# A change to a kernel

A Trainium2 kernel in Tile for eight cores. Each change is traced through the code before it is run; then its result is given, and at the end why.

## The inputs

From the reference program:

~~~python
D_MODEL = 1024
BATCH = 1
SEQ = 1024
DEPTH = 1
GRID_W = 64
HEAD_DIM = 64
N_HEADS_DIL = 8
N_HEADS_NA = 8
WIDTH_DIL = N_HEADS_DIL * HEAD_DIM
WIDTH_NA = N_HEADS_NA * HEAD_DIM
DIL_PATTERNS = ((128, 1), (512, 4), (2048, 16))
QUERY_BLOCK = 64
NA_ROWS_MAX = 8
NA_COLS = 16
T5_BUCKETS = 32
T5_MAX_DISTANCE = 1024
D_FF = 2816
CONV_WIDTH = 3
RMS_EPS = 1e-6
IN_SPLITS = (WIDTH_DIL, WIDTH_DIL, WIDTH_DIL, WIDTH_NA, WIDTH_NA, WIDTH_NA, D_MODEL, D_MODEL)
IN_COLS = sum(IN_SPLITS)
kernel_name = "hybrid_dilated_neighbourhood_gated_encoder"
_drawn_inputs = setup_float32
def setup_float32(seed: int = 0) -> dict:
    key = jax.random.key(0)
    ks = jax.random.split(key, 20)
    f32 = jnp.float32
    nrm = lambda k, shape, s: (jax.random.normal(k, shape, f32) * s)
    return {
        "x": nrm(ks[0], (BATCH, SEQ, D_MODEL), 1.0),
        "c": nrm(ks[1], (BATCH, D_MODEL), 1.0),
        "w_ada": nrm(ks[2], (DEPTH, D_MODEL, 6 * D_MODEL), D_MODEL ** -0.5),
        "b_ada": nrm(ks[3], (DEPTH, 6 * D_MODEL), 0.02),
        "g_mix": 1.0 + nrm(ks[4], (DEPTH, D_MODEL), 0.02),
        "w_in": nrm(ks[5], (DEPTH, D_MODEL, IN_COLS), D_MODEL ** -0.5),
        "rel_bias": nrm(ks[6], (T5_BUCKETS, N_HEADS_DIL), 0.5),
        "na_rpb": nrm(ks[7], (DEPTH, N_HEADS_NA, 2 * NA_ROWS_MAX - 1, 2 * NA_COLS - 1), 0.5),
        "w_branch_dil": nrm(ks[8], (DEPTH, WIDTH_DIL, D_MODEL), WIDTH_DIL ** -0.5),
        "w_branch_na": nrm(ks[9], (DEPTH, WIDTH_NA, D_MODEL), WIDTH_NA ** -0.5),
        "w_out": nrm(ks[10], (DEPTH, D_MODEL, D_MODEL), D_MODEL ** -0.5),
        "g_ffn": 1.0 + nrm(ks[11], (DEPTH, D_MODEL), 0.02),
        "w_up": nrm(ks[12], (DEPTH, D_MODEL, 2 * D_FF), D_MODEL ** -0.5),
        "conv_w": nrm(ks[13], (DEPTH, CONV_WIDTH, 2 * D_FF), CONV_WIDTH ** -0.5),
        "conv_b": nrm(ks[14], (DEPTH, 2 * D_FF), 0.01),
        "w_down": nrm(ks[15], (DEPTH, D_FF, D_MODEL), D_FF ** -0.5),
        "g_final": 1.0 + nrm(ks[16], (D_MODEL,), 0.02),
    }
def setup_float32(seed=0):
    import zlib
    import numpy as np
    out = dict(_drawn_inputs(seed))
    spreads = {}
    factors = {'g_mix': 8.0, 'g_ffn': 4.053, 'conv_b': 21.502, 'g_final': 8.289}
    for name, (base, spread) in spreads.items():
        noise = np.random.default_rng([zlib.crc32(name.encode()), seed]).standard_normal(out[name].shape)
        drawn = base * np.exp(spread * noise) if base else spread * noise
        out[name] = __import__('jax').numpy.asarray(drawn.astype(out[name].dtype))
    for name, factor in factors.items():
        out[name] = (out[name] * factor).astype(out[name].dtype)
    return out
def setup_inputs():
    return {k: jnp.asarray(v).astype(jnp.bfloat16) for k, v in setup_float32(0).items()}
~~~

## The kernel

This version passes the check below. Parts that the changes do not touch are left out, as marked.

~~~python
import math
import numpy as np
import concourse.bass as bass
import concourse.tile as tile
from concourse import mybir
from concourse.libnrt import PhysicalAddress, get_dma_mask_from_physical, logical_to_physical_core_id
DT = mybir.dt
BF = DT.bfloat16
F32 = DT.float32
F32R = DT.float32r
ALU = mybir.AluOpType
AF = mybir.ActivationFunctionType
AX = mybir.AxisListType
ET = mybir.EngineType
GROUPS = [list(range(8))]
NEG = -1.0e30
EPS = 1e-6
def input_shard_spec():
    c8 = ("core_a", "core_b", "hbm")
    return {
        "rel_bias": (None, c8),
        "na_rpb": (None, c8, None, None),
    }
def _bucket(rel):
    rel = np.asarray(rel)
    n = 16
    max_exact = 8
    sign = np.where(rel > 0, n, 0)
    a = np.abs(rel)
    af = np.maximum(a, 1).astype(np.float32)
    large = max_exact + (
        np.log(af / np.float32(max_exact)) / np.float32(math.log(1024 / max_exact)) * np.float32(n - max_exact)
    ).astype(np.int32)
    large = np.minimum(large, n - 1)
    return sign + np.where(a < max_exact, a, large)
N1 = 128 + 383
N2 = 511
def _consts():
# ... lines 39 to 69 left out
    rm = np.zeros((128, 2, 12), np.float32)
    for qg in range(2):
        row = 8 * qg + qr
        start = np.clip(row - 4, 0, 8)
        kr = np.arange(12) + (0 if qg == 0 else 4)
        rm[:, qg] = np.where((kr[None] >= start[:, None]) & (kr[None] < start[:, None] + 8), 0.0, NEG)
    cm = np.zeros((128, 3, 32), np.float32)
    for i, (q0, k0) in enumerate(((0, 0), (16, 8), (48, 32))):
# ... lines 78 to 92 left out
def _ap(base, offset, dims):
    return bass.AP(tensor=base.tensor, offset=base.offset + offset, ap=dims)
def kernel(tc, ins, outs):
    nc = tc.nc
    V, A, G, P, S = nc.vector, nc.scalar, nc.gpsimd, nc.tensor, nc.sync
    out = outs[0]
    C = {k: nc.inline_tensor(v, name="cst_" + k) for k, v in _consts().items()}
# ... lines 100 to 113 left out
    with es:
        W = es.enter_context(tc.sbuf_pool(name="W", bufs=1))
        D = es.enter_context(tc.tile_pool(name="D", bufs=1, space=bass.MemoryType.DRAM))
        PS = es.enter_context(tc.psum_pool(name="PS", bufs=1))
        def psA(shape, dtype, name):
            return PS.tile(shape, dtype, name=name, tag="A", bufs=5)
        def psB(shape, dtype, name):
            return PS.tile(shape, dtype, name=name, tag="A", bufs=5)
        def psG(shape, dtype, name):
            return PS.tile(shape, dtype, name=name, tag="G", bufs=1)
        def psO(shape, dtype, name):
            return PS.tile(shape, dtype, name=name, tag="O", bufs=2)
        def send(cc, nloc, arm, r, d, o, i, rs, ls, mask=0xFFFF):
            dphys = logical_to_physical_core_id(arm.logical - r + d, 0, trn_type="TRN2")
            pa = PhysicalAddress.from_phys(dphys, node_id=arm.node_id_4)
            m = get_dma_mask_from_physical(arm.pa.phys, dphys) & mask
            cc.remote_dma(o, i, remote_sem=rs, local_sem=ls, pid=pa.pnc, routing_id=pa.rid, dma_engine_mask=m)
            if arm.logical < 8 and nloc is not None:
                nloc[r] += bin(m).count("1")
        def rsqrt(dst, v, n, name):
            sh = W.tile([128, n], DT.int32, name="sh" + name)
            V.tensor_scalar(sh[:], v.bitcast(DT.int32), 1, None, op0=ALU.logical_shift_right)
            y0 = W.tile([128, n], DT.int32, name="y0" + name)
            V.tensor_scalar(y0[:], sh[:], -1.0, float(0x5F3759DF), op0=ALU.mult, op1=ALU.add)
            vh = W.tile([128, n], F32, name="vh" + name)
            V.tensor_scalar(vh[:], v, -0.5, None, op0=ALU.mult)
            y = y0[:].bitcast(F32)
            w_ = W.tile([128, n], F32, name="w" + name)
# ... lines 142 to 146 left out
        epst = W.tile([128, 1], F32, name="epst")
        V.memset(epst[:], EPS)
        warm = W.tile([1, 4], F32, name="warm")
        A.activation(warm[:, 0:1], epst[0:1, :], AF.Tanh)
        def inv_rms(dst, parts, n):
            V.tensor_reduce(parts[:, n : n + 1], parts[:, 0:n], axis=AX.X, op=ALU.add)
            A.activation(dst[:], parts[:, n : n + 1], AF.Sqrt, scale=1.0 / 1024, bias=epst[:])
            V.reciprocal(dst[:], dst[:])
        ada1 = W.tile([128, 16], F32, name="ada1")
        ada2 = W.tile([128, 32], F32, name="ada2")
        oall = W.tile([128, 8, 128], BF, name="oall")
# ... lines 158 to 163 left out
        phA = tc.alloc_tile_pool(name="phA", bufs=1)
        vec = W.tile([24, 128], BF, name="vec")
        A.dma_start(out=vec[0:8, :], in_=ins["c"][0].rearrange("(k p) -> k p", p=128))
        cbf = W.tile([128, 888], BF, name="cbf")
# ... lines 168 to 170 left out
        wa1 = W.tile([128, 8, 256], BF, name="wa1", tag="wa")
# ... lines 172 to 176 left out
        badar = phA.tile([1, 768], BF, name="badar")
        S.dma_start(out=badar[:, 0:256], in_=ins["b_ada"][:, bass.ds(pid_s * 256, 256)])
        xt = W.tile([128, 8, 1024], BF, name="xt", tag="bwB")
# ... lines 180 to 183 left out
        relb = W.tile([34, 1], BF, name="relb")
        G.memset(relb[32:34, :], 1.0)
        rp0 = W.tile([24, 64], BF, name="rp0")
# ... lines 187 to 189 left out
        onehot = phA.tile([34, N1 + N2], BF, name="onehot", tag="tb")
        A.dma_start(out=onehot[:], in_=C["onehot"][:, :])
        rscr = D.tile([24, 64], BF, name="rscr")
        G.dma_start(out=rscr[:], in_=rp0[:])
        Zf = phA.tile([128, 1024], BF, name="Zf", tag="tc")
        wqb = phA.tile([128, 8, 384], BF, name="wqb", tag="td")
        cf32 = W.tile([128, 644], F32, name="cf32")
# ... lines 197 to 199 left out
        xown = W.tile([128, 1024], BF, name="xown")
        ones1 = W.tile([1, 2], BF, name="ones1")
        V.memset(ones1[:, 0:1], 1.0)
        V.memset(ones1[:, 1:2], 0.0)
        onesf = W.tile([128, 128], F32, name="onesf")
        V.memset(onesf[:], 1.0)
        def colvec(i, name):
            pv_ = psB([128, 8 * i], BF, "pv" + name)
            P.transpose(pv_[:], vec[0 : 8 * i, :], identb[0 : 8 * i, 0 : 8 * i])
            cv_ = W.tile([128, 8 * i], F32, name="cv" + name)
            V.tensor_copy(cv_[:], pv_[:])
            return cv_
        colc = colvec(1, "c")
        th = W.tile([128, 8], F32, name="th")
        A.activation(th[:], colc[:], AF.Tanh, scale=0.5)
        thc = W.tile([128, 8], F32, name="thc")
        V.scalar_tensor_tensor(thc[:], th[:], 1.0, colc[:], op0=ALU.add, op1=ALU.mult)
        siluc = W.tile([128, 8, 2], BF, name="siluc")
        V.tensor_scalar(siluc[:, :, 0], thc[:], 0.5, None, op0=ALU.mult)
        V.scalar_tensor_tensor(siluc[:, :, 1], thc[:], 0.5, siluc[:, :, 0], op0=ALU.mult, op1=ALU.subtract)
        def ada_part(wt, nb, b0, dst, name):
            pa_ = psB([128, nb, 2], F32, name)
            for i in range(nb):
                for k in range(8):
                    P.matmul(
                        pa_[:, i, :], lhsT=wt[:, k, 128 * i : 128 * i + 128], rhs=siluc[:, k, :],
                        start=(k == 0), stop=False, skip_group_check=True,
                    )
                P.matmul(
                    pa_[:, i, :], lhsT=badar[0:1, b0 + 128 * i : b0 + 128 * i + 128], rhs=ones1[:],
                    start=False, stop=True, skip_group_check=True,
                )
            V.tensor_reduce(dst[:], pa_[:], axis=AX.X, op=ALU.add)
        ada1s = W.tile([128, 2], F32, name="ada1s")
# ... lines 234 to 241 left out
        def load_wq(js):
            for j in js:
                c0 = (0, 1536, 512, 2048, 1024, 2560)[j]
                S.dma_start(
                    out=wqb[:, :, 64 * j : 64 * j + 64],
                    in_=w_in[:, bass.ds(pid_s * 64 + c0, 64)].rearrange("(k p) c -> p k c", p=128),
                )
        load_wq((0, 1))
# ... lines 250 to 254 left out
        cvr = W.tile([88, 128], BF, name="cvr")
        for hf in range(2):
            off = pid_s % 2 * 1408 + 2816 * hf
            for k in range(3):
                S.dma_start(
                    out=cvr[44 * hf + 11 * k : 44 * hf + 11 * k + 11, :],
                    in_=ins["conv_w"][0, k, bass.ds(off, 1408)].rearrange("(f p) -> f p", p=128),
                )
            S.dma_start(
                out=cvr[44 * hf + 33 : 44 * hf + 44, :],
                in_=ins["conv_b"][0, bass.ds(off, 1408)].rearrange("(f p) -> f p", p=128),
            )
        hmk = W.tile([128, 2], F32, name="hmk")
        S.dma_start(out=hmk[:], in_=C["halomask"][bass.ds(pid_s, 1), :].to_broadcast([128, 2]))
        G.dma_start(
            out=Zf[:], in_=_ap(rscr[:], 0, [[64, 8], [1, 16], [1, 1024]]),
        )
        brow = phA.tile([1, N1 + N2], BF, name="brow", tag="ta")
        for i, (a0, n) in enumerate(((0, N1), (N1, N2))):
            pb = psB([1, n], F32, f"pbr{i}")
            P.matmul(pb[:], lhsT=relb[:], rhs=onehot[:, a0 : a0 + n], start=True, stop=True)
            A.copy(brow[:, a0 : a0 + n], pb[:])
        scr = D.tile([1, N1 + N2], BF, name="scr")
        G.dma_start(out=scr[:], in_=brow[:])
        skew = phA.tile([128, 896], BF, name="skew")
        G.dma_start(out=skew[:, 0:384], in_=_ap(scr[:], 0, [[1, 128], [1, 384]]))
        G.dma_start(
            out=skew[:, 384:896].rearrange("p (b u) -> p b u", b=2), in_=_ap(scr[:], N1 + 128, [[1, 128], [-128, 2], [1, 256]])
        )
        xT = W.tile([128, 8, 1024], F32R, name="xT", tag="big2")
        ss = W.tile([128, 9], F32, name="ss")
        rstd = W.tile([128, 9], F32, name="rstd")
        P1 = phA.tile([128, 8, 256], BF, name="P1")
        rstdb = phA.tile([128, 1024], F32, name="rstdb", tag="t4")
        def square_sum(src, col, on_act):
            if on_act:
                A.activation(P1[:, 0:4, :].rearrange("p a b -> p (a b)"), src, AF.Square, accum_out=ss[:, col : col + 1])
            else:
                V.tensor_tensor_reduce(
                    P1[:, 4:8, :].rearrange("p a b -> p (a b)"), src, src, scale=1.0, scalar=0.0, op0=ALU.mult, op1=ALU.add,
                    accum_out=ss[:, col : col + 1],
                )
        def stats(lo, hi, name):
            V.tensor_scalar(ss[:, lo:hi], ss[:, lo:hi], 1.0 / 1024, EPS, op0=ALU.mult, op1=ALU.add)
            rsqrt(rstd[:, lo:hi], ss[:, lo:hi], hi - lo, name)
        def transpose_x(h):
            for kp in range(4):
                pt = psA([128, 2, 512], BF, f"ptx{h}_{kp}")
                for kk in range(2):
                    k = 2 * kp + kk
                    for q in range(4):
                        P.transpose(
                            pt[:, kk, 128 * q : 128 * q + 128], xt[:, 4 * h + q, 128 * k : 128 * k + 128], identb
                        )
                dst = xT[:, 2 * kp : 2 * kp + 2, 512 * h : 512 * h + 512]
                if kp % 2 == 0:
                    A.copy(dst, pt[:])
                else:
                    V.tensor_copy(dst, pt[:])
        def token_squares(h):
            for q in range(4):
                square_sum(xt[:, 4 * h + q, :], 4 * h + q, h == 0 or q % 2 == 0)
            if h == 1:
                square_sum(xown[:], 8, True)
        def token_stats(h):
            stats(4 * h, 4 * h + 4 + h, f"x{h}")
        def spread_rstd(h):
            pr = psB([128, 512], F32, f"pr{h}")
            for q in range(4):
                P.matmul(
                    pr[:, 128 * q : 128 * q + 128],
                    lhsT=rstd[:, 4 * h + q : 4 * h + q + 1].to_broadcast([128, 128]), rhs=identf, start=True, stop=True,
                )
            A.copy(rstdb[:, 512 * h : 512 * h + 512], pr[:])
        token_squares(0)
        transpose_x(0)
        token_stats(0)
        spread_rstd(0)
        colg = colvec(3, "g")
        aco = W.tile([128, 8], F32, name="aco")
        V.scalar_tensor_tensor(aco[:], ada1[:, 8:16], 1.0, colg[:, 8:16], op0=ALU.add, op1=ALU.mult)
        wqr = W.tile([128, 8, 384], F32R, name="wqr", tag="bwA")
        def fold(ct, e):
            for kh in range(2):
                ks, cs_ = slice(4 * kh, 4 * kh + 4), slice(128 * ct, 128 * ct + 128)
                e.tensor_tensor(
                    wqr[:, ks, cs_], wqb[:, ks, cs_], aco[:, ks].unsqueeze(2).to_broadcast([128, 4, 128]), op=ALU.mult
                )
        fold(0, V)
        bhl = W.tile([128, 8, 2], BF, name="bhl")
        V.tensor_copy(bhl[:, :, 0], ada1[:, 0:8])
        V.tensor_tensor(bhl[:, :, 1], ada1[:, 0:8], bhl[:, :, 0], op=ALU.subtract)
        transpose_x(1)
        fold(1, G)
        fold(2, V)
        qT = phA.tile([128, 1024], F32R, name="qT")
        kT = phA.tile([128, 1024], F32R, name="kT")
        vT = phA.tile([128, 1024], BF, name="vT")
        bq = W.tile([128, 3], F32, name="bq")
        def qkv(h):
            sl = slice(512 * h, 512 * h + 512)
            for ct in range(3):
                pq = psB([128, 512], F32, f"pq{h}{ct}")
                for k in range(8):
                    P.matmul(
                        pq[:], lhsT=wqr[:, k, 128 * ct : 128 * ct + 128], rhs=xT[:, k, sl],
                        start=(k == 0), stop=(k == 7),
                    )
                if h == 0 and ct == 0:
                    pbq = psO([128, 3, 2], F32, "pbq")
                    for c_ in range(3):
                        for k in range(8):
                            P.matmul(
                                pbq[:, c_, :], lhsT=wqb[:, k, 128 * c_ : 128 * c_ + 128], rhs=bhl[:, k, :],
                                start=(k == 0), stop=(k == 7), skip_group_check=True,
                            )
                    V.tensor_reduce(bq[:], pbq[:], axis=AX.X, op=ALU.add)
                    V.tensor_scalar(bq[:, 0:1], bq[:, 0:1], 0.125, None, op0=ALU.mult)
                tq = phA.tile([128, 512], F32, name=f"tq{h}{ct}", tag="sb", bufs=4)
                V.tensor_tensor(tq[:], pq[:], rstdb[:, sl], op=ALU.mult)
                if ct == 0:
                    A.activation(qT[0:64, sl], tq[0:64, :], AF.Identity, scale=0.125, bias=bq[0:64, 0:1])
                    A.activation(
                        qT[64:128, sl].rearrange("d (b r c) -> d r b c", b=4, c=16),
                        tq[64:128, :].rearrange("d (r b c) -> d r b c", b=4, c=16), AF.Identity, scale=0.125,
                        bias=bq[64:128, 0:1],
                    )
                else:
                    A.activation((kT if ct == 1 else vT)[:, sl], tq[:], AF.Identity, bias=bq[:, ct : ct + 1])
        qkv(0)
        token_squares(1)
        token_stats(1)
        spread_rstd(1)
        b1 = phA.tile([128, 384], BF, name="b1")
        b2 = phA.tile([128, 2, 256], BF, name="b2")
        Z = phA.tile([128, 16, 64], BF, name="Z")
        for i, (src, n, dst) in enumerate(
            (
                (skew[:, 0:384], 384, b1[:]),
                (skew[:, 384:896], 512, b2[:].rearrange("p a b -> p (a b)")),
                (Zf[:, 0:512], 512, Z[:, 0:8, :].rearrange("p a b -> p (a b)")),
                (Zf[:, 512:1024], 512, Z[:, 8:16, :].rearrange("p a b -> p (a b)")),
            )
        ):
            pfl = psB([128, n], F32, f"pfl{i}")
            P.matmul(pfl[:], lhsT=flipb, rhs=src, start=True, stop=True)
            A.copy(dst, pfl[:])
        xho = phA.tile([128, 1024], BF, name="xho")
        V.tensor_scalar(xho[:], xown[:], rstd[:, 8:9], None, op0=ALU.mult)
        pxo = psB([128, 8, 128], BF, "pxo")
        for k in range(8):
            P.transpose(pxo[:, k, :], xho[:, 128 * k : 128 * k + 128], identb)
        hown = phA.tile([128, 8, 128], BF, name="hown")
        for k in range(8):
            if k % 2 == 0:
                A.activation(hown[:, k, :], pxo[:, k, :], AF.Identity, bias=ada1[:, k : k + 1], scale=aco[:, k : k + 1])
            else:
                V.tensor_scalar(
                    hown[:, k, :], pxo[:, k, :], aco[:, k : k + 1], ada1[:, k : k + 1], op0=ALU.mult, op1=ALU.add
                )
        qkv(1)
        pcv = psB([128, 88], BF, "pcv")
        P.transpose(pcv[:], cvr[:], identb[0:88, 0:88])
        cv = W.tile([128, 88], F32, name="cv")
        V.tensor_copy(cv[:], pcv[:])
        nab = phA.tile([128, 2, 3, 12, 32], BF, name="nab")
        for qg in range(2):
            e0 = 4 if qg == 0 else 0
            eng = V if qg == 0 else G
            for ci, sh in enumerate((0, -8, -16)):
                dst = nab[:, qg, ci, :, :]
                eng.tensor_tensor(
                    dst, Z[:, e0 : e0 + 12, 16 + sh : 48 + sh],
                    namask[:, 12 * qg : 12 * qg + 12].unsqueeze(2).to_broadcast([128, 12, 32]), op=ALU.add,
                )
                eng.tensor_tensor(
                    dst, dst,
                    namask[:, 24 + 32 * ci : 56 + 32 * ci].unsqueeze(1).to_broadcast([128, 12, 32]), op=ALU.add,
                )
        wg = W.tile([128, 8, 2048], BF, name="wg", tag="big1")
# ... lines 435 to 440 left out
        wa2 = W.tile([128, 8, 512], BF, name="wa2", tag="wa")
# ... lines 442 to 444 left out
        wo = W.tile([128, 8, 1024], BF, name="wo", tag="bwB")
# ... lines 446 to 450 left out
        wb = W.tile([128, 8, 1024], BF, name="wb", tag="bwA")
        for i, nm_ in enumerate(("w_branch_dil", "w_branch_na")):
            for k in range(0, 4, 2):
                S.dma_start(
                    out=wb[:, 4 * i + k : 4 * i + k + 2, :],
                    in_=ins[nm_][0, 128 * k : 128 * k + 256, :].rearrange("(k p) c -> p k c", p=128),
                )
        tg = W.tile([128, 16, 128], BF, name="tg")
        gate_ps = {}
        def gate_step(c):
            q, j = c // 4, c % 4
            if j == 0:
                gate_ps[q] = psG([128, 4, 128], F32, f"pg{q}")
            pg = gate_ps[q]
            for k in range(8):
                P.matmul(
                    pg[:, j, :], lhsT=wg[:, k, 128 * c : 128 * c + 128], rhs=hown[:, k, :],
                    start=(k == 0), stop=(k == 7), skip_group_check=True,
                )
            if j == 3:
                A.activation(tg[:, 4 * q : 4 * q + 4, :], pg[:], AF.Tanh, scale=0.5)
        Vd = phA.tile([128, 19, 64], BF, name="Vd", tag="tc")
        Vn = phA.tile([128, 16, 64], BF, name="Vn", tag="tb")
        starts = [0, 128] + [64 + 128 * i for i in range(7)] + [768, 896]
        vN = phA.tile([128, 4, 16, 32], BF, name="vN", tag="t4")
        def v_dil():
            pvd = psB([128, 16, 64], BF, "pvd")
            for i, k0 in enumerate(starts):
                P.transpose(pvd[:, i, :], vT[0:64, k0 : k0 + 128], identb[0:64, 0:64])
            A.copy(Vd[:, 0:11, :], pvd[:, 0:11, :])
            pvc = psB([128, 16, 64], BF, "pvc")
            for i in range(8):
                r, kb = i // 2, i % 2
                P.transpose(
                    pvc[:, i, :], vT[0:64, :].rearrange("d (l r) -> d r l", r=4)[:, r, 128 * kb : 128 * kb + 128],
                    identb[0:64, 0:64],
                )
            A.copy(Vd[:, 11:19, :], pvc[:, 0:8, :])
        def v_na():
            for cb, c0 in enumerate((0, 8, 24, 32)):
                G.tensor_copy(
                    vN[64:128, cb, :, :], vT[64:128, :].rearrange("d (r c) -> d r c", c=64)[:, :, c0 : c0 + 32]
                )
            pvn = psB([128, 16, 64], BF, "pvn")
            for i in range(16):
                g_, cb = i // 4, i % 4
                P.transpose(
                    pvn[:, i, :], vN[64:128, cb, 4 * g_ : 4 * g_ + 4, :].rearrange("d r c -> d (r c)"),
                    identb[64:128, 64:128],
                )
            A.copy(Vn[:], pvn[:])
        nm = W.tile([128, 24], F32, name="nm")
        ll = W.tile([128, 24], F32, name="ll")
        P2 = phA.tile([128, 8, 256], BF, name="P2")
        Pn = phA.tile([128, 8, 384], BF, name="Pn", tag="td")
        def softmax_piece(ps_ap, bias_ap, dst, col, n):
            sb = phA.tile([128, n], F32, name=f"sb{col}", tag="sb", bufs=4)
            V.tensor_tensor_reduce(
                sb[:], ps_ap, bias_ap, scale=-1.0, scalar=3.0e38, op0=ALU.add, op1=ALU.min,
                accum_out=nm[:, col : col + 1],
            )
            A.activation(
                dst, sb[:], AF.Exp, scale=-1.0, bias=nm[:, col : col + 1], accum_out=ll[:, col : col + 1]
            )
        k0s = [0] + [128 * t - 64 for t in range(1, 7)] + [768]
        for tp in range(4):
            ps_ = psA([128, 2, 256], F32, f"s1_{tp}")
            for j in range(2):
                t = 2 * tp + j
                P.matmul(
                    ps_[:, j, :], lhsT=qT[0:64, 128 * t : 128 * t + 128], rhs=kT[0:64, k0s[t] : k0s[t] + 256],
                    start=True, stop=True,
                )
            for j in range(2):
                t = 2 * tp + j
                u0 = k0s[t] - 128 * t + 64 + 64
                softmax_piece(ps_[:, j, :], b1[:, u0 : u0 + 256], P1[:, t, :], t, 256)
            gate_step(2 * tp)
            gate_step(2 * tp + 1)
        v_dil()
        q4 = qT[0:64, :].rearrange("d (l r) -> d r l", r=4)
        k4 = kT[0:64, :].rearrange("d (l r) -> d r l", r=4)
        for r in range(4):
            ps_ = psA([128, 2, 256], F32, f"s2_{r}")
            for qb in range(2):
                P.matmul(
                    ps_[:, qb, :], lhsT=q4[:, r, 128 * qb : 128 * qb + 128], rhs=k4[:, r, :], start=True, stop=True
                )
            for qb in range(2):
                softmax_piece(ps_[:, qb, :], b2[:, qb, :], P2[:, 2 * r + qb, :], 8 + 2 * r + qb, 256)
            gate_step(8 + 2 * r)
            gate_step(9 + 2 * r)
        ada2s = W.tile([128, 4], F32, name="ada2s")
        ada_part(wa2, 4, 256, ada2s, "pa2")
        for arm in tc.SwitchCoreId([ET.Pool], n=128):
            r = arm.logical % 8
            for k in range(8):
                d = r ^ k
                send(c1, n1, arm, r, d, ada2[:, 4 * r : 4 * r + 4], ada2s[:], c1.sems[1], c1.sems[3])
        c1.wait_inc(c1.sems[1], 96, acquire=[ada2[:]], expected_ns=2000)
        C2 = phA.tile([128, 4, 2, 8], F32, name="C2")
        for w_, srcv in ((0, nm), (1, ll)):
            V.tensor_tensor(
                C2[:, :, w_, :].rearrange("p r (q g) -> p r q g", g=4),
                srcv[:, 8:16].rearrange("p (r q) -> p r q", q=2).unsqueeze(3).to_broadcast([128, 4, 2, 4]),
                gmask.unsqueeze(1).unsqueeze(1).to_broadcast([128, 4, 2, 4]), op=ALU.mult,
            )
        pm = psB([128, 16], F32, "pm")
        for r in range(4):
            P.matmul(
                pm[:], lhsT=sel[:, r, :], rhs=C2[:, r, :, :].rearrange("p a b -> p (a b)"),
                start=(r == 0), stop=(r == 3),
            )
        m2l2 = phA.tile([128, 16], F32, name="m2l2")
        V.tensor_copy(m2l2[:], pm[:])
        nM = phA.tile([128, 8], F32, name="nM")
        V.tensor_tensor(nM[:], nm[:, 0:8], m2l2[:, 0:8], op=ALU.min)
        dd = phA.tile([128, 16], F32, name="dd")
        V.tensor_tensor(dd[:, 0:8], nM[:], nm[:, 0:8], op=ALU.subtract)
        V.tensor_tensor(dd[:, 8:16], nM[:], m2l2[:, 0:8], op=ALU.subtract)
        ee = phA.tile([128, 16], F32, name="ee")
        A.activation(ee[:], dd[:], AF.Exp)
        la = phA.tile([128, 16], F32, name="la")
        V.tensor_tensor(la[:, 0:8], ee[:, 0:8], ll[:, 0:8], op=ALU.mult)
        V.tensor_tensor(la[:, 8:16], ee[:, 8:16], m2l2[:, 8:16], op=ALU.mult)
        rL = phA.tile([128, 8], F32, name="rL")
        V.tensor_tensor(rL[:], la[:, 0:8], la[:, 8:16], op=ALU.add)
        V.reciprocal(rL[:], rL[:])
        f1 = phA.tile([128, 8], F32, name="f1")
        V.tensor_tensor(f1[:], ee[:, 0:8], rL[:], op=ALU.mult)
        f2n = phA.tile([128, 8], BF, name="f2n")
        V.tensor_tensor(f2n[:], ee[:, 8:16], rL[:], op=ALU.mult)
        pf = psB([128, 4, 8], F32, "pf")
        for r in range(4):
            P.matmul(pf[:, r, :], lhsT=selT[:, r, :], rhs=f2n[:], start=True, stop=True)
        f2g = phA.tile([128, 4, 2, 4], F32, name="f2g")
        V.tensor_tensor(
            f2g[:], pf[:].rearrange("p r (q g) -> p r q g", g=4),
            gmask.unsqueeze(1).unsqueeze(1).to_broadcast([128, 4, 2, 4]), op=ALU.mult,
        )
        f2 = phA.tile([128, 8], F32, name="f2")
        V.tensor_reduce(f2[:].rearrange("p (r q) -> p r q", q=2), f2g[:], axis=AX.X, op=ALU.add)
        O = [psO([128, 512], F32, f"O{i}") for i in range(2)]
        started = set()
        def pv(half, lo, cols_ap, lhsT, rhs):
            key = (half, lo)
            P.matmul(
                cols_ap, lhsT=lhsT, rhs=rhs, start=key not in started, stop=True, skip_group_check=True,
            )
            started.add(key)
        diags = {}
        def diag(fac, key):
            if key not in diags:
                dg = phA.tile([128, 128], BF, name=f"dg{key}", tag="dg", bufs=4)
                (G if key[0] == "n" else V).tensor_scalar(dg[:], identb, fac, None, op0=ALU.mult)
                diags[key] = dg
            return diags[key]
        def flip(pieces, idx):
            n = len(pieces)
            pt = psB([128, 4, 128], F32, f"pt{idx}")
            for j, (pap, fac, nmz) in enumerate(pieces):
                dg = diag(fac, nmz)
                P.matmul(pt[:, j, :], lhsT=pap, rhs=dg[:], start=True, stop=True)
            sbt = phA.tile([128, 4, 128], BF, name=f"sbt{idx}", tag="sbt", bufs=3)
            if idx % 2 == 0:
                V.tensor_copy(sbt[:, 0:n, :], pt[:, 0:n, :])
            else:
                A.copy(sbt[:, 0:n, :], pt[:, 0:n, :])
            return sbt
        v_na()
        kn = kT[64:128, :].rearrange("d (r c) -> d r c", c=64)
        rn = phA.tile([128, 8], F32, name="rn")
        on = [O[i][64:128, :].rearrange("d (r c) -> d r c", c=64) for i in range(2)]
        def na_scores(b):
            qg, cb = b // 4, b % 4
            c0 = (0, 8, 24, 32)[cb]
            ci = (0, 1, 1, 2)[cb]
            ps_ = psA([128, 12, 32], F32, f"s3_{b}")
            P.matmul(
                ps_[:], lhsT=qT[64:128, 128 * b : 128 * b + 128],
                rhs=kn[:, 4 * qg : 4 * qg + 12, c0 : c0 + 32], start=True, stop=True,
            )
            softmax_piece(
                ps_[:].rearrange("p a b -> p (a b)"), nab[:, qg, ci, :, :].rearrange("p a b -> p (a b)"),
                Pn[:, b, :], 16 + b, 384,
            )
            V.reciprocal(rn[:, b : b + 1], ll[:, 16 + b : 17 + b])
        def na_pv(b):
            qg, cb = b // 4, b % 4
            sbt = flip([(Pn[:, b, 128 * kg : 128 * kg + 128], rn[:, b : b + 1], f"n{b}") for kg in range(3)], b)
            for kg in range(3):
                pv(qg, 64, on[qg][:, :, 16 * cb : 16 * cb + 16], Vn[:, 4 * (qg + kg) + cb, :], sbt[:, kg, :])
        def dil1_pv(tp):
            pieces = []
            for j in range(2):
                t = 2 * tp + j
                for u in range(2):
                    pieces.append((P1[:, t, 128 * u : 128 * u + 128], f1[:, t : t + 1], f"a{t}"))
            sbt = flip(pieces, 8 + tp)
            for j in range(2):
                t = 2 * tp + j
                for u in range(2):
                    vi = starts.index(k0s[t] + 128 * u) if t in (0, 7) else 2 + (k0s[t] + 128 * u - 64) // 128
                    pv(t // 4, 0, O[t // 4][0:64, 128 * (t % 4) : 128 * (t % 4) + 128], Vd[:, vi, :], sbt[:, 2 * j + u, :])
        def dil2_pv(r):
            pieces = []
            for qb in range(2):
                for kb in range(2):
                    pieces.append(
                        (P2[:, 2 * r + qb, 128 * kb : 128 * kb + 128], f2[:, 2 * r + qb : 2 * r + qb + 1], f"c{r}{qb}")
                    )
            sbt = flip(pieces, 12 + r)
            for qb in range(2):
                for kb in range(2):
                    pv(
                        qb, 0, O[qb][0:64, :].rearrange("d (l r) -> d r l", r=4)[:, r, :],
                        Vd[:, 11 + 2 * r + kb, :], sbt[:, 2 * qb + kb, :],
                    )
        for b in range(8):
            na_scores(b)
            if b % 2 == 0:
                dil1_pv(b // 2)
            else:
                dil2_pv(b // 2)
            if b > 0:
                na_pv(b - 1)
        na_pv(7)
        oT = phA.tile([128, 1024], BF, name="oT", tag="ta")
        V.tensor_copy(oT[:, 0:512], O[0][:])
        A.copy(oT[:, 512:1024], O[1][:])
        for arm in tc.SwitchCoreId([ET.Pool], n=128):
            r = arm.logical % 8
            p0 = 64 * (r % 2)
            for k in range(8):
                d = r ^ k
                for br in range(2):
                    send(
                        c1, n1, arm, r, d, oall[p0 : p0 + 64, 4 * br + r // 2, :],
                        oT[64 * br : 64 * br + 64, 128 * d : 128 * d + 128], c1.sems[2], c1.sems[3],
                    )
        c1.wait_inc(c1.sems[2], 192, acquire=[oall[:]], expected_ns=2000)
        assert len(set(n1)) == 1
        c1.wait_inc(c1.sems[3], n1[0], acquire_for_writing=[oT[:], ada1s[:], ada2s[:]], block_collective=True)
        a2 = W.tile([128, 8], F32, name="a2")
        V.scalar_tensor_tensor(a2[:], ada2[:, 16:24], 1.0, colg[:, 16:24], op0=ALU.add, op1=ALU.mult)
        par_ = psB([32, 128], F32, "par_")
        P.transpose(par_[:], ada2[:], identf)
        arow = W.tile([32, 128], BF, name="arow")
        V.tensor_copy(arow[:], par_[:])
        gscr = D.tile([32, 128], BF, name="gscr")
        G.dma_start(out=gscr[:], in_=arow[:])
        phA.release()
        cc_stack.close()
        ph3 = tc.alloc_tile_pool(name="ph3", bufs=1)
        h2all = ph3.tile([128, 2, 8, 130], BF, name="h2all")
        halo = ph3.tile([128, 2, 8], BF, name="halo")
        apeer = ph3.tile([128, 11, 128], BF, name="apeer")
        fin = ph3.tile([128, 7, 1024], BF, name="fin")
        c2 = es.enter_context(
            tc.collective(replica_groups=GROUPS, shared_outs=[h2all[:], halo[:], apeer[:], fin[:]], sems=7)
        )
        n2 = [0] * 8
        gb = ph3.tile([128, 2, 1024], BF, name="gb")
        for i in range(2):
            G.dma_start(out=gb[:, i, :], in_=_ap(gscr[:], 24 * 128 * i, [[0, 128], [1, 1024]]))
        wup = W.tile([128, 8, 2, 1408], BF, name="wup", tag="big2")
        def load_up(f0, f1, gate):
            cs_ = slice(128 * f0, 128 * f1)
            V.tensor_copy(wup[0:1, 0, 0, 128 * f0 : 128 * f0 + 1], gate)
            for k in range(0, 8, 4):
                for hf in range(2):
                    S.dma_start(
                        out=wup[:, k : k + 4, hf, cs_],
                        in_=w_up[
                            128 * k : 128 * k + 512, bass.ds(par_s * 1408 + (2816 * hf + 128 * f0), 128 * (f1 - f0))
                        ].rearrange("(k p) c -> p k c", p=128),
                    )
        load_up(0, 3, oall[0:1, 0, 0:1])
        load_up(3, 6, oall[0:1, 0, 0:1])
        gfb = ph3.tile([128, 1024], BF, name="gfb")
        G.dma_start(out=gfb[:], in_=_ap(ins["g_final"][:], 0, [[0, 128], [1, 1024]]))
        mg = ph3.tile([128, 8, 128], BF, name="mg")
        for q in range(2):
            py = []
            for br in range(2):
                pp = psA([128, 4, 128], F32, f"py{q}{br}")
                for j in range(4):
                    c = 4 * q + j
                    for k in range(4):
                        P.matmul(
                            pp[:, j, :], lhsT=wb[:, 4 * br + k, 128 * c : 128 * c + 128], rhs=oall[:, 4 * br + k, :],
                            start=(k == 0), stop=(k == 3), skip_group_check=True,
                        )
                py.append(pp)
            ma = ph3.tile([128, 512], BF, name=f"ma{q}", tag="ma")
            mb = ph3.tile([128, 512], BF, name=f"mb{q}", tag="mb")
            for br, mm in ((0, ma), (1, mb)):
                V.scalar_tensor_tensor(
                    mm[:], tg[:, 8 * br + 4 * q : 8 * br + 4 * q + 4, :].rearrange("p a b -> p (a b)"), 1.0,
                    py[br][:].rearrange("p a b -> p (a b)"), op0=ALU.add, op1=ALU.mult,
                )
            V.tensor_tensor(mg[:, 4 * q : 4 * q + 4, :].rearrange("p a b -> p (a b)"), ma[:], mb[:], op=ALU.add)
        A.activation(warm[:, 1:2], mg[0:1, 0, 0:1], AF.Sqrt, scale=0.0)
        x2 = ph3.tile([128, 1024], F32, name="x2")
        x2b = ph3.tile([128, 1024], BF, name="x2b")
        s2 = ph3.tile([128, 4], F32, name="s2")
        for q in range(2):
# ... lines 758 to 761 left out
            for i, (c0, c1_) in enumerate(((0, 512),) if q == 0 else ((0, 256), (256, 512))):
                sp, n_ = slice(512 * q + c0, 512 * q + c1_), c1_ - c0
                V.scalar_tensor_tensor(x2[:, sp], pw[:, c0:c1_], 0.5, gb[:, 0, sp], op0=ALU.mult, op1=ALU.mult)
                V.tensor_tensor(x2[:, sp], x2[:, sp], xown[:, sp], op=ALU.add)
                jk = ph3.tile([128, 512], BF, name=f"jq{q}{i}", tag="jk")
                A.activation(jk[:, 0:n_], x2[:, sp], AF.Square, accum_out=s2[:, q + i : q + i + 1])
                G.tensor_copy(x2b[:, sp], x2[:, sp])
        r2 = ph3.tile([128, 1], F32, name="r2")
        inv_rms(r2, s2, 3)
        dg2 = ph3.tile([128, 128], BF, name="dg2")
        V.tensor_scalar(dg2[:], identb, r2[:], None, op0=ALU.mult)
        h2own = ph3.tile([128, 8, 130], BF, name="h2own")
        for e_ in (0, 129):
            G.memset(h2own[:, :, e_ : e_ + 1], 0.0)
        for q in range(2):
            ph = psA([128, 4, 128], F32, f"ph{q}")
            for j in range(4):
                c = 4 * q + j
                P.matmul(ph[:, j, :], lhsT=x2b[:, 128 * c : 128 * c + 128], rhs=dg2[:], start=True, stop=True)
            for j in range(4):
                c = 4 * q + j
# ... lines 783 to 793 left out
        hs = ph3.tile([128, 2, 8], BF, name="hs")
# ... lines 795 to 813 left out
        wdn = W.tile([128, 22, 1024], BF, name="wdn", tag="big1")
# ... lines 815 to 823 left out
        act = ph3.tile([128, 2, 11, 128], BF, name="act")
        aown = ph3.tile([128, 11, 128], BF, name="aown")
        for f in range(11):
            res = []
            for hf in range(2):
                pu = (psA if hf == 0 else psB)([128, 2, 130], F32, f"pu{f}{hf}")
                for k in range(8):
                    P.matmul(
# ... lines 832 to 834 left out
                y = ph3.tile([128, 2, 128], F32, name=f"y{f}{hf}", tag="y", bufs=4)
                ci = 44 * hf + f
                A.activation(
                    y[:], pu[:, :, 1:129], AF.Identity, scale=cv[:, ci + 11 : ci + 12], bias=cv[:, ci + 33 : ci + 34]
                )
                V.scalar_tensor_tensor(y[:], pu[:, :, 0:128], cv[:, ci : ci + 1], y[:], op0=ALU.mult, op1=ALU.add)
                V.scalar_tensor_tensor(y[:], pu[:, :, 2:130], cv[:, ci + 22 : ci + 23], y[:], op0=ALU.mult, op1=ALU.add)
                res.append(y)
            ge = ph3.tile([128, 2, 128], F32, name=f"ge{f}", tag="ge", bufs=2)
# ... lines 844 to 852 left out
        x3 = ph3.tile([128, 1024], F32, name="x3")
        s3 = ph3.tile([128, 4], F32, name="s3")
        pd = [psO([128, 512], F32, f"pd{q}") for q in range(2)]
        for half in range(2):
            for q in range(2):
                for kt in range(11 * half, 11 * half + 11):
                    lhs = aown[:, kt, :] if kt < 11 else apeer[:, kt - 11, :]
                    P.matmul(
                        pd[q][:], lhsT=lhs, rhs=wdn[:, kt, 512 * q : 512 * q + 512], start=(kt == 0), stop=(kt == 21),
                        skip_group_check=True,
                    )
        A.activation(warm[:, 3:4], act[0:1, 0, 10, 0:1], AF.Sqrt, scale=0.0)
        x3g = ph3.tile([128, 1024], F32, name="x3g")
        pieces = ((0, 512), (512, 768), (768, 1024))
        for i, (c0, c1_) in enumerate(pieces):
            sl = slice(c0, c1_)
            V.tensor_tensor(x3[:, sl], pd[c0 // 512][:, c0 % 512 : c0 % 512 + c1_ - c0], gb[:, 1, sl], op=ALU.mult)
            V.tensor_tensor(x3[:, sl], x3[:, sl], x2[:, sl], op=ALU.add)
            jk = ph3.tile([128, 512], BF, name=f"jk{i}", tag="jk")
            A.activation(jk[:, 0 : c1_ - c0], x3[:, sl], AF.Square, accum_out=s3[:, i : i + 1])
            G.tensor_tensor(x3g[:, sl], x3[:, sl], gfb[:, sl], op=ALU.mult)
        r3 = ph3.tile([128, 1], F32, name="r3")
        inv_rms(r3, s3, 3)
        fo = ph3.tile([128, 1024], BF, name="fo")
        V.tensor_scalar(fo[:, 0:512], x3g[:, 0:512], r3[:], None, op0=ALU.mult)
        A.activation(fo[:, 512:1024], x3g[:, 512:1024], AF.Copy, scale=r3[:])
        for arm in tc.SwitchCoreId([ET.Pool, ET.SP], n=128):
            r = arm.logical % 8
            for q in range(2):
# ... lines 882 to 884 left out
                else:
                    c2.wait_inc(c2.sems[3 + q], 80, acquire=[fin[:, :, sl]], expected_ns=2000)
                    S.dma_start(out=out[0, 0:128, sl], in_=fo[:, sl])
                    S.dma_start(out=out[0, 128:1024, sl].rearrange("(r p) c -> p r c", p=128), in_=fin[:, :, sl])
            c2.wait_inc(c2.sems[5], n2[r], block_collective=True)
        ph3.release()
~~~

## The check

Each version is built for the chip and then run in the instruction-level simulator with its race detector on. The run must end, and the outputs must be finite and agree with the reference within bounds. A version can fail by a data race, a semaphore race, a deadlock, NaN or inf, wrong values, a read of memory that it has not written, or a refusal by the build. The simulator fills memory that was never written with NaN and refuses most reads of bytes that still belong to an earlier tile. Tile gives a tile its slot at its first write; tiles of one tag take their slots in the order in which the code first writes them, while other ready work may be reordered; a deadlock over slots is found when the kernel is built. The race detector takes semaphore waits and drains, with what follows from them, as order. Queue order serves between TensorE's matmuls and transposes, except in the row-tile case below; on another engine it does not order a compute instruction's write after an earlier compute instruction's read, whatever the distance. It also counts as data races, when nothing orders them, two engines on one PSUM bank and 32-partition quadrant, reads included; two matmuls from different row tiles of one tiling mode into one bank and quadrant; and two Pool instructions in which different Q7 cores both read or both write the same 16 partitions, the cores being counted from each operand's start partition. A wait on an engine's compute instruction covers its earlier compute instructions. Most reads of SBUF or PSUM bytes last written under another tensor's name are refused, padding included.

## Change 1, to the kernel above

~~~diff
--- before.py
+++ after.py
@@ -328,8 +328,6 @@
             A.copy(rstdb[:, 512 * h : 512 * h + 512], pr[:])
         token_squares(0)
         transpose_x(0)
-        token_stats(0)
-        spread_rstd(0)
         colg = colvec(3, "g")
         aco = W.tile([128, 8], F32, name="aco")
         V.scalar_tensor_tensor(aco[:], ada1[:, 8:16], 1.0, colg[:, 8:16], op0=ALU.add, op1=ALU.mult)
@@ -341,6 +339,8 @@
                     wqr[:, ks, cs_], wqb[:, ks, cs_], aco[:, ks].unsqueeze(2).to_broadcast([128, 4, 128]), op=ALU.mult
                 )
         fold(0, V)
+        token_stats(0)
+        spread_rstd(0)
         bhl = W.tile([128, 8, 2], BF, name="bhl")
         V.tensor_copy(bhl[:, :, 0], ada1[:, 0:8])
         V.tensor_tensor(bhl[:, :, 1], ada1[:, 0:8], bhl[:, :, 0], op=ALU.subtract)
@@ -525,9 +525,8 @@
                 t = 2 * tp + j
                 u0 = k0s[t] - 128 * t + 64 + 64
                 softmax_piece(ps_[:, j, :], b1[:, u0 : u0 + 256], P1[:, t, :], t, 256)
-            gate_step(2 * tp)
-            gate_step(2 * tp + 1)
         v_dil()
+        v_na()
         q4 = qT[0:64, :].rearrange("d (l r) -> d r l", r=4)
         k4 = kT[0:64, :].rearrange("d (l r) -> d r l", r=4)
         for r in range(4):
@@ -538,8 +537,26 @@
                 )
             for qb in range(2):
                 softmax_piece(ps_[:, qb, :], b2[:, qb, :], P2[:, 2 * r + qb, :], 8 + 2 * r + qb, 256)
-            gate_step(8 + 2 * r)
-            gate_step(9 + 2 * r)
+        kn = kT[64:128, :].rearrange("d (r c) -> d r c", c=64)
+        rn = phA.tile([128, 8], F32, name="rn")
+        def na_scores(b):
+            qg, cb = b // 4, b % 4
+            c0 = (0, 8, 24, 32)[cb]
+            ci = (0, 1, 1, 2)[cb]
+            ps_ = psA([128, 12, 32], F32, f"s3_{b}")
+            P.matmul(
+                ps_[:], lhsT=qT[64:128, 128 * b : 128 * b + 128],
+                rhs=kn[:, 4 * qg : 4 * qg + 12, c0 : c0 + 32], start=True, stop=True,
+            )
+            softmax_piece(
+                ps_[:].rearrange("p a b -> p (a b)"), nab[:, qg, ci, :, :].rearrange("p a b -> p (a b)"),
+                Pn[:, b, :], 16 + b, 384,
+            )
+            V.reciprocal(rn[:, b : b + 1], ll[:, 16 + b : 17 + b])
+        for b in range(8):
+            na_scores(b)
+        for c in range(16):
+            gate_step(c)
         ada2s = W.tile([128, 4], F32, name="ada2s")
         ada_part(wa2, 4, 256, ada2s, "pa2")
         for arm in tc.SwitchCoreId([ET.Pool], n=128):
@@ -601,7 +618,7 @@
         diags = {}
         def diag(fac, key):
             if key not in diags:
-                dg = phA.tile([128, 128], BF, name=f"dg{key}", tag="dg", bufs=4)
+                dg = phA.tile([128, 128], BF, name=f"dg{key}", tag="dg", bufs=8)
                 (G if key[0] == "n" else V).tensor_scalar(dg[:], identb, fac, None, op0=ALU.mult)
                 diags[key] = dg
             return diags[key]
@@ -611,30 +628,13 @@
             for j, (pap, fac, nmz) in enumerate(pieces):
                 dg = diag(fac, nmz)
                 P.matmul(pt[:, j, :], lhsT=pap, rhs=dg[:], start=True, stop=True)
-            sbt = phA.tile([128, 4, 128], BF, name=f"sbt{idx}", tag="sbt", bufs=3)
+            sbt = phA.tile([128, 4, 128], BF, name=f"sbt{idx}", tag="sbt", bufs=5)
             if idx % 2 == 0:
                 V.tensor_copy(sbt[:, 0:n, :], pt[:, 0:n, :])
             else:
                 A.copy(sbt[:, 0:n, :], pt[:, 0:n, :])
             return sbt
-        v_na()
-        kn = kT[64:128, :].rearrange("d (r c) -> d r c", c=64)
-        rn = phA.tile([128, 8], F32, name="rn")
         on = [O[i][64:128, :].rearrange("d (r c) -> d r c", c=64) for i in range(2)]
-        def na_scores(b):
-            qg, cb = b // 4, b % 4
-            c0 = (0, 8, 24, 32)[cb]
-            ci = (0, 1, 1, 2)[cb]
-            ps_ = psA([128, 12, 32], F32, f"s3_{b}")
-            P.matmul(
-                ps_[:], lhsT=qT[64:128, 128 * b : 128 * b + 128],
-                rhs=kn[:, 4 * qg : 4 * qg + 12, c0 : c0 + 32], start=True, stop=True,
-            )
-            softmax_piece(
-                ps_[:].rearrange("p a b -> p (a b)"), nab[:, qg, ci, :, :].rearrange("p a b -> p (a b)"),
-                Pn[:, b, :], 16 + b, 384,
-            )
-            V.reciprocal(rn[:, b : b + 1], ll[:, 16 + b : 17 + b])
         def na_pv(b):
             qg, cb = b // 4, b % 4
             sbt = flip([(Pn[:, b, 128 * kg : 128 * kg + 128], rn[:, b : b + 1], f"n{b}") for kg in range(3)], b)
@@ -667,14 +667,11 @@
                         Vd[:, 11 + 2 * r + kb, :], sbt[:, 2 * qb + kb, :],
                     )
         for b in range(8):
-            na_scores(b)
+            na_pv(b)
             if b % 2 == 0:
                 dil1_pv(b // 2)
             else:
                 dil2_pv(b // 2)
-            if b > 0:
-                na_pv(b - 1)
-        na_pv(7)
         oT = phA.tile([128, 1024], BF, name="oT", tag="ta")
         V.tensor_copy(oT[:, 0:512], O[0][:])
         A.copy(oT[:, 512:1024], O[1][:])
~~~

### Trace

1. Hunks in order.
- 1 and 2: `token_stats(0)` and `spread_rstd(0)` move below `fold(0, V)`; this touches `ss`, `rstd`, `rstdb` and the PSUM tag "A" order (pvg, then pr0).
- 3: the `gate_step` calls leave the first score loop (tag "G"); `v_na()` moves up behind `v_dil()` (vN "t4", Vn "tb", pvn "A").
- 4: gates leave the second loop; `kn`, `rn`, `na_scores` move up; all eight `na_scores` run, then sixteen gates.
- 5: "dg" goes from 4 to 8 buffers.
- 6: "sbt" goes from 3 to 5; the old definitions are removed.
- 7: the value loop is now `na_pv(b)`, then `dil1_pv` or `dil2_pv`.

2. Hunks 1 and 2. Does `fold(0, V)` read anything of the moved calls? It reads `wqb` and `aco`; `aco` comes from `ada1` and `colg`. `token_stats(0)` needs `ss[:, 0:4]`, written by `token_squares(0)` above. `rstdb[:, 0:512]` is still written before `qkv(0)` reads `rstdb[:, sl]`. The "A" order becomes ptx0_0..3, pvg, pr0, then ptx1; each is evacuated by an A or V copy that needs nothing later. Closed by `A.copy(rstdb[:, 512 * h ...], pr[:])` before `qkv(0)`.

3. Early `v_na`. vN takes slot "t4" from `rstdb`, whose last reader is `V.tensor_tensor(tq[:], pq[:], rstdb[:, sl]...)` of `qkv(1)`, traced above. Vn takes "tb" from `onehot`, last read by the pbr matmuls. vT is complete after `qkv(1)`. The transposes of `vN[64:128]` contract on the row tile at 64, those of `v_dil` on rows 0..63: could they meet in one bank? pvd, pvc and pvn are three tiles of tag "A", 16*64*2 = 2048 bytes, one bank each, so two live ones never share. Nothing is left open there.

4. Pool neighbours of the vN copies. They start at partition 64 for both operands, so the same cores take each trip, and the four trips write different `cb` planes. The preceding Pool work is the qg=1 half of `nab`, which writes other bytes. The later `diag` multiplies write "dg" slots and read `rn`, written by V. Tile supplies the cross-engine waits.

5. `na_scores` for b = 0, 4, 7. b=0: qg 0, cb 0, rows 0..11, columns 0..31, `Pn[:, 0, :]`, column 16. b=4: qg 1, rows 4..15, column 20. b=7: cb 3, columns 32..63, ci 2, column 23, the last of `nm`'s 24. `Pn` takes "td" from `wqb`, last read by folds and pbq, all earlier. `nab` is written before. `rn[:, b]` is filled by `V.reciprocal` before any `na_pv`. PSUM: each s3 tile is 12*32*4 = 1536 bytes, one bank; five slots rotate and each frees after the V reduction reads it. The "sb" tag has four slots, freed by the Exp. No trip waits on a later one.

6. Gates after the scores. c=0..3 fill pg0 and j=3 runs the Tanh into `tg[:, 0:4, :]`; c=4 opens pg1 in the single "G" slot, waiting on that Tanh alone. The last, c=15, ends pg3. The four groups in one bank are serial, each with k=0 `start`; the earlier groups are finished, so clearing their bits leaves data intact, as the Trainium skill's PSUM page says only bits are cleared. `tg` is read much later by mm.

7. Value loop. First writes of "O": `na_pv(0)` writes O[0] (half 0, lo 64), then `dil1_pv(0)` O[0] lo 0; b=1 `dil2_pv(0)` writes O[1] lo 0 for qb=1; `na_pv(4)` first touches O[1] lo 64. Order O0, O1 stays. Each key starts once; lo 0 owns quadrants 0,1 and lo 64 quadrants 2,3, so a start never clears the other key's bits. b//2 yields 0..3 for both dil kinds: all four tp and all four r are covered, and eight `na_pv`. "dg" use at b=0: n0, a0, a1; at b=1: n1, c00, c01; keys are never revisited after leaving. No stale factor, no slot cycle.

8. Space. Do four more "dg" (128*2 = 256 bytes each, +1024) and two more "sbt" (4*128*2 = 1024 each, +2048) fit? The growth is 3072 bytes, so the sum is needed, with slots padded to 32 bytes.
W, shared tags: wa 8192, bwB 16384, big2 (wup) 45056, bwA 16384, big1 (wdn) 45056: 131072.
W, rest: oall 2048, vec 256, cbf 1792, cf32 2592, xown 2048, onesf 512, cvr 256, tg 4096, cv 352, arow 256, rp0 128, ada1 64, ada2 128, nm and ll 192, colg 96, ss and rstd 128, and about twenty-three tiles of 32 bytes including the printed rsqrt temporaries: about 15680. W is about 146752.

9. phA after the change: badar 1536, tb 2048, tc 2432, td 6144, ta 2048, skew 1792, P1 4096, t4 4096, qT 4096, kT 4096, vT 2048, sb 8192, b1 768, b2 1024, Z 2048, xho 2048, hown 2048, nab 4608, P2 4096, C2 256: 59520. Small ones (m2l2, dd, ee, la, f2g, the rest) 576, giving 60096. dg 2048 and sbt 5120: 67264. W + phA = 214016.
The SBUF page of the Trainium skill gives 224 KiB active less 16 KiB of DMA scratch, about 208 KiB = 212992. The sum is over by 1024. Unpadded, it drops by under 600 and is still over.

10. Does the same sum reject the passing code? Old phA: 64192, total 210944. ph3: h2all 4160, halo 32, apeer 2816, fin 14336, gb 4096, gfb 2048, mg 2048, ma and mb 2048, x2 4096, x2b 2048, jk 1024, dg2 256, h2own 2080, hs 32, act 5632, aown 2816, y 4096, ge 2048, x3 4096, x3g 4096, fo 2048, four small 128: 66080; total 212832. Both fit under 212992, the second by 160 bytes, so the count agrees with the earlier version. phA and ph3 do not coexist (`phA.release()` precedes), so phA now sets the peak.
Lines left out (parts of rsqrt and others) could only add tiles to W, not remove any.

11. Weighing. Ordering, slots, banks and coverage close in steps 2 to 7; no semaphore line changes. The one fault found is in step 9: the deeper "dg" and "sbt" tags push W + phA about 1 KiB over the usable partition, met at build time on every schedule. The remaining doubt is the exact limit, which the skill gives as approximate. The forecast is a refusal for lack of space.

Verdict before the run: the build refuses it (chance of passing: 30 in 100).

### Result

The version was refused by the build.

~~~text
ValueError: Not enough space for pool "phA" with 65.6875 kb per partition, max_allocated=0 in MemoryType.SB. There was 64.53125 kb per partition left
Pool allocated at kernel.py:164
~~~

## Trying a fix

Step 9 found it. Its phA sum of 67264 bytes is the message's 65.6875 kb; the 64.53125 kb left are 66080 bytes, so the excess is 1184. Deeper "dg" and "sbt" add 3072 where only 1888 fit: three more "dg" and one more "sbt" need 1792.

~~~diff
--- before.py
+++ after.py
@@ -619,5 +619,5 @@
         def diag(fac, key):
             if key not in diags:
-                dg = phA.tile([128, 128], BF, name=f"dg{key}", tag="dg", bufs=8)
+                dg = phA.tile([128, 128], BF, name=f"dg{key}", tag="dg", bufs=7)
                 (G if key[0] == "n" else V).tensor_scalar(dg[:], identb, fac, None, op0=ALU.mult)
                 diags[key] = dg
@@ -629,5 +629,5 @@
                 dg = diag(fac, nmz)
                 P.matmul(pt[:, j, :], lhsT=pap, rhs=dg[:], start=True, stop=True)
-            sbt = phA.tile([128, 4, 128], BF, name=f"sbt{idx}", tag="sbt", bufs=5)
+            sbt = phA.tile([128, 4, 128], BF, name=f"sbt{idx}", tag="sbt", bufs=4)
             if idx % 2 == 0:
                 V.tensor_copy(sbt[:, 0:n, :], pt[:, 0:n, :])
~~~

phA falls by 256 + 1024 bytes to 65984, under 66080 by 96. Both tags stay deeper than in the passing kernel, and no factor is revisited, so no slot cycle arises. The remaining risk is a fault hidden by the refusal: the early vN copies start at partition 64 right behind the Pool half of nab, which starts at partition 0, so other cores serve the same partitions with no evident wait between. That weighs considerably. Chance of passing: 62 in 100.

The patched version passed the check.

The pass confirms that the shallower tags fit (the margin of 96 bytes is arithmetic from the message, not a reported number) and that the check reports no second fault, so the vN copies behind nab drew no report; the patched version was not run on a chip. The patch cures the shortage. It gives up one of the four added "dg" slots and one of the two added "sbt" slots. Leaving "dg" at 8 and "sbt" at 3 would also fit by the arithmetic; that was not run.

## Why change 1 failed

The deciding rule comes from the message: a pool's slots, each tag counted at its full depth, must fit what the live pools leave of a partition. The code supplies the sizes; the SBUF page of the Trainium skill gives about 208 KiB usable. Before the change the four "dg" and three "sbt" slots kept phA at 64192 bytes, within the room left.

On a chip. The build refuses this version, so no program exists and nothing reaches a chip.

The trace in hindsight. The forecast before the run was right, and step 9 decided it: its phA sum is exactly the pool size in the message.

Step 9 is false in "The sum is over by 1024": the true excess is 1184. Step 10 is false in "the second by 160 bytes": its own ph3 total equals the room that the message reports, so by that count the margin is 0. Both errors come from setting a W total of 146752 against a limit of 212992. The message reports only the room left; with 212992 usable, it implies a W of 146912. The limit is one that the skill gives only as approximate.

The patched version keeps the reordered scores, gates and value loop and passes, which agrees with the closings of steps 2 to 7 as far as the check can see.

To carry over. When a change raises `bufs` on tags of a nearly full SBUF pool, multiply each slot's padded bytes by the added depth, and set the pool's whole sum against the room left beside the pools that are live with it.
